# A change to a kernel

A Trainium2 kernel in Tile for eight cores. Each change is traced through the code before it is run; then its result is given, and at the end why.

## The inputs

From the reference program:

~~~python
D_MODEL = 2048
BATCH = 1
SEQ = 256
DEPTH = 2
CTX_LEN = 256
GRID_W = 64
CHUNK = 128
EPS = 1e-6
A_HEADS = 4
A_DIM = 128
A_WIDTH = A_HEADS * A_DIM
B_HEADS = 8
B_KV_HEADS = 2
HEAD_DIM = 128
B_GROUP = B_HEADS // B_KV_HEADS
B_WIDTH = B_HEADS * HEAD_DIM
B_KV_WIDTH = B_KV_HEADS * HEAD_DIM
WINDOW = 128
ROPE_THETA = 10000.0
ROPE_FREQS = HEAD_DIM // 4
C_GROUPS = 4
C_DIM = 128
C_WIDTH = C_GROUPS * C_DIM
MIX_WIDTH = A_WIDTH + B_WIDTH + C_WIDTH
SPLIT_SIZES = (A_WIDTH, A_WIDTH, A_WIDTH, B_WIDTH, B_KV_WIDTH, B_KV_WIDTH, B_WIDTH, C_WIDTH, C_WIDTH)
IN_COLS = 3 * A_WIDTH + 2 * B_WIDTH + 2 * B_KV_WIDTH + 2 * C_WIDTH
NEG_INF = -1e30
kernel_name = "hybrid_gmlp_swa_fnet_diffusion_trunk"
_drawn_inputs = setup_float32
def setup_float32(seed: int = 0) -> dict:
    key = jax.random.key(0)
    ks = jax.random.split(key, 20)
    nrm = jax.random.normal
    f32 = jnp.float32
    return {
        "x": nrm(ks[0], (BATCH, SEQ, D_MODEL), f32),
        "c": nrm(ks[1], (BATCH, D_MODEL), f32),
        "ctx": nrm(ks[2], (BATCH, CTX_LEN, D_MODEL), f32),
        "c_ctx": nrm(ks[3], (D_MODEL,), f32),
        "w_mod": nrm(ks[4], (DEPTH, D_MODEL, 3 * D_MODEL), f32) * D_MODEL ** -0.5,
        "b_mod": nrm(ks[5], (DEPTH, 3 * D_MODEL), f32) * 0.01,
        "g_pre": 1.0 + 0.01 * nrm(ks[6], (DEPTH, D_MODEL), f32),
        "g_post": 1.0 + 0.01 * nrm(ks[7], (DEPTH, D_MODEL), f32),
        "w_in": nrm(ks[8], (DEPTH, D_MODEL, IN_COLS), f32) * D_MODEL ** -0.5,
        "w_out": nrm(ks[9], (DEPTH, MIX_WIDTH, D_MODEL), f32) * MIX_WIDTH ** -0.5,
        "g_sgu": 1.0 + 0.01 * nrm(ks[10], (DEPTH, A_WIDTH), f32),
        "w_sgu": nrm(ks[11], (DEPTH, A_HEADS, CHUNK, CHUNK), f32) * CHUNK ** -0.5,
        "b_sgu": nrm(ks[12], (DEPTH, A_HEADS, CHUNK), f32) * 0.01,
        "sink": nrm(ks[13], (DEPTH, B_HEADS), f32) * 0.5,
        "w_fourier": nrm(ks[14], (DEPTH, C_GROUPS, C_DIM, C_DIM), f32) * C_DIM ** -0.5,
        "b_fourier": nrm(ks[15], (DEPTH, C_GROUPS, C_DIM), f32) * 0.01,
    }
def setup_float32(seed=0):
    import zlib
    import numpy as np
    out = dict(_drawn_inputs(seed))
    spreads = {}
    factors = {'b_mod': 3.051,
     'g_pre': 5.301,
     'g_post': 7.411,
     'g_sgu': 8.0,
     'b_sgu': 8.0,
     'sink': 8.0,
     'b_fourier': 8.0}
    for name, (base, spread) in spreads.items():
        noise = np.random.default_rng([zlib.crc32(name.encode()), seed]).standard_normal(out[name].shape)
        drawn = base * np.exp(spread * noise) if base else spread * noise
        out[name] = __import__('jax').numpy.asarray(drawn.astype(out[name].dtype))
    for name, factor in factors.items():
        out[name] = (out[name] * factor).astype(out[name].dtype)
    return out
def setup_inputs():
    return {k: jnp.asarray(v).astype(jnp.bfloat16) for k, v in setup_float32(0).items()}
~~~

## The kernel

This version passes the check below. Parts that the changes do not touch are left out, as marked.

~~~python
import math
import ml_dtypes
import numpy as np
import concourse.bass as bass
from concourse import mybir
from concourse.libnrt import PhysicalAddress, get_dma_mask_from_physical, logical_to_physical_core_id
BF = mybir.dt.bfloat16
F32 = mybir.dt.float32
FP = mybir.dt.float16
ACT = mybir.ActivationFunctionType
ALU = mybir.AluOpType
AX = mybir.AxisListType
GROUPS = [list(range(8))]
D = 2048
EPS = 1e-6
SCALE = 128 ** -0.5
def input_shard_spec():
    return {"w_out": (None, None, ("core_a", "core_b", "hbm"))}
def _const_blob():
    t = np.arange(256)
    d = np.arange(128)
    freqs = 10000.0 ** (-np.arange(32) / 32.0)
# ... lines 23 to 31 left out
    cc = 2 * np.pi * np.outer(d, d) / 128
# ... lines 33 to 59 left out
def kernel(tc, ins, outs):
# ... lines 61 to 67 left out
    with (
# ... lines 69 to 71 left out
        tc.psum_pool(name="pj", bufs=3) as pj,
        tc.psum_pool(name="tr", bufs=2) as tr,
        tc.psum_pool(name="sc", bufs=3) as scp,
    ):
        def tl(shape, dt, name, tag=None):
            return ap_.tile(shape, dt, name=name, tag=tag or name)
        TS = [slice(0, 256), slice(256, 512)]
        em = [tl([128, 8, 8], F32, f"em{l}") for l in range(2)]
        ev = [tl([128, 8, 2], F32, f"ev{i}") for i in range(3)]
        ey = [[tl([128, 8, 256], BF, f"ey{s}{j}") for j in range(2)] for s in range(2)]
        ess = [tl([128, 8, 2], F32, f"ess{s}") for s in range(2)]
        es2 = [tl([128, 8, 2], F32, f"es2{s}") for s in range(2)]
        hT = tl([128, 2, 8, 512], BF, "hT")
        es1 = [tl([128, 8, 1], F32, f"es1{t}") for t in range(2)]
        eo = [hT[:, 1, 4 * j:4 * j + 4, :].rearrange("p a (b c) -> p (a b) c", c=256) for j in range(2)]
        kraw = [tl([128, 512], FP, f"kraw{l}") for l in range(2)]
        vT = [tl([128, 512], FP, f"vT{l}") for l in range(2)]
        xT = [tl([128, 512], FP, f"xT{l}") for l in range(2)]
        shared = em + ev + ey[0] + ey[1] + ess + es2 + [hT] + es1 + kraw + vT + xT
        blob = tl([128, blob_np.shape[1]], BF, "blob")
        C = lambda n: blob[:, off[n][0]:off[n][1]]
        C16 = lambda n: blob16[:, off16[n][0]:off16[n][1]]
        blob16 = tl([128, blob16_np.shape[1]], FP, "blob16")
        cvec = tl([128, 16, 2], BF, "cvec")
        SYNC = mybir.DependencyInfo(mybir.DependencyClass.Sync, mybir.DependencyReason.DATA)
        window = []
        lim = [4.0]
        def ld(out, in_, cost):
            i = nc.sync.dma_start(out=out, in_=in_)
            while window and sum(c for _, c in window) > lim[0]:
                old = window.pop(0)[0]
                tc.add_manual_dep(i.ins, old.ins.name, SYNC, reason="pace")
            window.append((i, cost))
        xt_in = []
        def load_x(i):
            t = wp.tile([128, D], BF, name=f"xt{i}", tag=f"wi1{i + 1}")
            src = ins["x"] if i < 2 else ins["ctx"]
            ld(t[:], src[0, (i % 2) * 128:(i % 2) * 128 + 128, :], 1.6)
            xt_in.append(t[:])
        wm = {}
        def load_mod(l, j, tag):
            t = wp.tile([128, 16, 256], BF, name=f"wm{l}{j}", tag=tag)
            for q in range(2):
                ld(t[:, 8 * q:8 * q + 8],
                   ins["w_mod"][l, :, bass.ds(pid * 256 + j * D, 256)].rearrange("(p k) c -> p k c", k=16)[:, 8 * q:8 * q + 8], 1.6)
            wm[l, j] = t
        wi = {}
        def load_in(l, blks):
            w = ins["w_in"][l]
            segs = [
                (0, 0, 64, 2560 + (pid // 4) * 128 + (grp % 2) * 256 + par * 64),
                (0, 64, 128, pid * 64 + 4096),
                (1, 0, 64, pid * 64),
                (1, 64, 128, pid * 64 + 512),
                (2, 0, 128, pid * 128 + 1536),
                (3, 0, 128, pid * 128 + 3072),
                (4, 0, 64, pid * 64 + 1024),
                (4, 64, 128, pid * 64 + 4608),
            ]
            for b, lo, hi, o in sorted((q for q in segs if q[0] in blks), key=lambda q: blks.index(q[0])):
                if (l, b) not in wi:
                    wi[l, b] = wp.tile([128, 16, 128], BF, name=f"wi{l}{b}", tag="wi00" if (l, b) == (1, 3) else f"wi{l}{b}")
                n = 1 if hi - lo == 64 else 2
                for q in range(n):
                    ks = slice(q * 16 // n, (q + 1) * 16 // n)
                    ld(wi[l, b][:, ks, lo:hi], w[:, bass.ds(o, hi - lo)].rearrange("(k p) c -> p k c", p=128)[:, ks], 1.46)
        wo = {}
        def load_out(l):
            t = wp.tile([128, 2, 8, 256], BF, name=f"wo{l}")
            w = ins["w_out"][l]
            ld(t[0:64, 0], w[0:512, :].rearrange("(r p) c -> p r c", p=64), 0.8)
            ld(t[64:128, 0], w[1536:2048, :].rearrange("(r p) c -> p r c", p=64), 0.8)
            for q in range(2):
                ld(t[:, 1, 4 * q:4 * q + 4], w[512 + 512 * q:1024 + 512 * q, :].rearrange("(r p) c -> p r c", p=128), 0.8)
            wo[l] = t
        junk = wp.tile([128, D], BF, name="junk", tag="wi10")
        junk2 = wp.tile([128, D], BF, name="junk2", tag="wmC")
# ... lines 149 to 189 left out
        def powr(out, in_, e=nh):
            nc.gpsimd.tensor_tensor(out=out, in0=in_, in1=e, op=ALU.pow)
        ccm = tc.collective(replica_groups=GROUPS, shared_outs=[t[:] for t in shared], sems=30)
        with ccm as cc:
            sems = list(cc.sems)
            def bcast(dst, src, pat="R p f -> S p R f"):
                s = sems.pop(0)
                inc = cc.remote_dma_broadcast_einops(dst, src, remote_sem=s, repeat=pat)
                cc.wait_inc(s, inc, acquire=[dst])
            def arms():
                for arm in tc.SwitchCoreId([mybir.EngineType.Pool], n=512):
                    lg = int(arm.logical)
                    base = lg - lg % 8
                    def phys(r, arm=arm, base=base):
                        p = logical_to_physical_core_id(base + r, arm.node_id_4, trn_type="TRN2")
                        pa = PhysicalAddress.from_phys(p)
                        return pa.rid, pa.pnc, get_dma_mask_from_physical(arm.pa.phys, p)
                    yield lg % 8, phys
            def send_kvx(l, s, kvx):
                sem = sems.pop(0)
                for rank, phys in arms():
# ... lines 211 to 223 left out
                    for t in tr_:
                        cc.remote_dma_fused([t])
                cc.wait_inc(sem, 96, acquire=[kraw[l][:, TS[s]], vT[l][:, TS[s]], xT[l][:, TS[s]]])
            th = tl([128, 16, 2], F32, "th")
            nc.scalar.activation(th[:], cvec[:], ACT.Tanh, scale=0.5)
# ... lines 229 to 233 left out
            vc_p = tr.tile([128, 10], BF, name="vc_p", tag="tr")
# ... lines 235 to 244 left out
            def mod_part(l, js):
                for j in js:
                    ps = tr.tile([128, 2, 4], F32, name="modps", tag="tr")
                    for b in range(2):
                        for k in range(16):
                            nc.tensor.matmul(ps[:, b], lhsT=wm[l, j][:, k, b * 128:b * 128 + 128], rhs=sc[:, k, :],
                                             start=(k == 0), stop=False)
                        nc.tensor.matmul(ps[:, b], lhsT=bm[:, l, j, b * 128:b * 128 + 128], rhs=two[:], start=False, stop=True)
                    nc.vector.tensor_reduce(out=modv[l][:, j], in_=ps[:].rearrange("p b (h s) -> p b s h", h=2), axis=AX.X, op=ALU.add)
            def mod_send(l):
                nc.vector.tensor_copy(pm[l][:, :, 2:4], modv[l][:, 0])
                for b in range(2):
                    nc.vector.tensor_scalar(out=pm[l][:, b, 0:2], in0=modv[l][:, 1, b], scalar1=1.0, scalar2=gpre_f[:, l, b:b + 1],
                                            op0=ALU.add, op1=ALU.mult)
                bcast(em[l][:], pm[l][:].rearrange("p a b -> p (a b)"))
            def gates(l):
                mod_part(l, [2])
                for b in range(2):
                    nc.vector.tensor_scalar(out=gg[l][:, b], in0=modv[l][:, 2, b], scalar1=gpost_f[:, l, b:b + 1], scalar2=None, op0=ALU.mult)
            h0 = tl([128, 16, 512], FP, "h0")
            rsa = tl([128, 4], F32, "rsa")
            rs0 = tl([128, 4], F32, "rs0")
            dgx = tl([128, 4, 128], FP, "dgx")
            H = D // 2
            def xtile(i):
                nc.scalar.activation(junk[:, 0:H], xt_in[i][:, 0:H], ACT.Square, accum_out=rs0[:, i:i + 1])
                nc.vector.scalar_tensor_tensor(out=junk2[:, 0:H], in0=xt_in[i][:, H:D], scalar=1.0, in1=xt_in[i][:, H:D], op0=ALU.mult, op1=ALU.mult,
                                               accum_out=rsa[:, i:i + 1])
                nc.vector.tensor_tensor(out=rs0[:, i:i + 1], in0=rs0[:, i:i + 1], in1=rsa[:, i:i + 1], op=ALU.add)
                nc.vector.tensor_scalar(out=rs0[:, i:i + 1], in0=rs0[:, i:i + 1], scalar1=1.0 / D, scalar2=EPS, op0=ALU.mult, op1=ALU.add)
                powr(rs0[:, i:i + 1], rs0[:, i:i + 1], nh[:, 0:1])
                nc.vector.tensor_scalar(out=dgx[:, i], in0=C16("ident16"), scalar1=rs0[:, i:i + 1], scalar2=None, op0=ALU.mult)
            def xtrans(s):
                for g in range(8):
                    tp = tr.tile([128, 2, 256], F32, name="tp", tag="tr")
                    for kk in range(2):
                        k = g * 2 + kk
                        for t in range(2):
                            nc.tensor.matmul(tp[:, kk, t * 128:t * 128 + 128], lhsT=xt_in[2 * s + t][:, k * 128:k * 128 + 128], rhs=dgx[:, 2 * s + t],
                                             start=True, stop=True)
                    for kk in range(2):
                        k = g * 2 + kk
                        r, b = k // 2, k % 2
                        G = em[0][:, r, b * 4 + s:b * 4 + s + 1]
                        sh = em[0][:, r, b * 4 + 2 + s:b * 4 + 3 + s]
                        if kk % 2 == 0:
                            nc.vector.tensor_scalar(out=h0[:, k, TS[s]], in0=tp[:, kk], scalar1=G, scalar2=sh, op0=ALU.mult, op1=ALU.add)
                        else:
                            nc.scalar.activation(h0[:, k, TS[s]], tp[:, kk], ACT.Identity, bias=sh, scale=G)
            def x_own():
                for i in range(4):
                    nc.gpsimd.tensor_copy(xo[:, i], xt_in[i][:, bass.ds(pid * 256, 256)])
            xoT = tl([128, 2, 512], BF, "xoT")
            wsT = tl([128, 2, 128], BF, "wsT")
# ... lines 299 to 301 left out
            bfh = tl([128, 2], F32, "bfh")
            snf = tl([128, 2], F32, "snf")
            nsnf = tl([128, 2], F32, "nsnf")
            def consts():
                rp_ = tr.tile([128, 260], F32, name="rp_", tag="tr")
                nc.tensor.matmul(rp_[:, 0:258], lhsT=C("ones")[0:1, :], rhs=rw[:, 0:258], start=True, stop=True)
                nc.vector.tensor_scalar(out=gsh[:], in0=vcol[0:64, 8:10], scalar1=0.5, scalar2=None, op0=ALU.mult)
                nc.vector.tensor_scalar(out=bsh[:].rearrange("p l q -> p (l q)"), in0=rp_[0:64, 0:256], scalar1=0.5, scalar2=None, op0=ALU.mult)
                nc.vector.tensor_scalar(out=bfh[64:128], in0=vcol[64:128, 8:10], scalar1=0.5, scalar2=None, op0=ALU.mult)
                nc.vector.tensor_copy(snf[:], rp_[:, 256:258])
                nc.vector.tensor_scalar(out=nsnf[:], in0=rp_[:, 256:258], scalar1=-1.0, scalar2=None, op0=ALU.mult)
                for l in range(2):
                    tp = tr.tile([128, 128], BF, name="tp3", tag="tr")
                    nc.tensor.transpose(tp[:], wsg[:, l], C("ident"))
                    nc.vector.tensor_copy(wsT[:, l], tp[:])
                    fp = tr.tile([128, 128], F32, name="fp", tag="tr")
                    nc.tensor.matmul(fp[:, 0:64], lhsT=C("cc"), rhs=wfo[:, l], start=True, stop=True)
                    nc.tensor.matmul(fp[:, 64:128], lhsT=C("sc"), rhs=wfo[:, l], start=True, stop=True)
                    nc.scalar.mul(fw[:, l], fp[:], 0.5 / math.sqrt(256.0 * 128.0))
                for b in range(2):
                    tp = tr.tile([128, 4, 128], BF, name="tp2", tag="tr")
                    for i in range(4):
                        nc.tensor.transpose(tp[:, i], xo[:, i, b * 128:b * 128 + 128], C("ident"))
                    nc.vector.tensor_copy(xoT[:, b], tp[:].rearrange("p a b -> p (a b)"))
            r2b = [tl([128, 256], F32, f"r2b{s}") for s in range(2)]
            iv2 = [tl([1, 256], BF, f"iv2{s}") for s in range(2)]
            crow = tl([1, 6, 128], BF, "crow")
            def inproj(l, b, s):
                ps = pj.tile([128, 256], F32, name="ps", tag="pj")
                for k in range(16):
                    rhs = h0[:, k, TS[s]] if l == 0 else hT[:, s, k // 2, (k % 2) * 256:(k % 2) * 256 + 256]
                    nc.tensor.matmul(ps[:], lhsT=wi[l, b][:, k, :], rhs=rhs, start=(k == 0), stop=(k == 15 and l == 0))
                if l == 0:
                    return ps
                nc.tensor.matmul(ps[:], lhsT=crow[:, 5 if s else b, :], rhs=iv2[s][:], start=False, stop=True)
                sb = wk.tile([128, 256], FP, name="pjsb", bufs=3)
                nc.vector.tensor_tensor(out=sb[:], in0=ps[:], in1=r2b[s][:], op=ALU.mult)
                return sb
            st_ = {}
            def blk_kvx(l, s):
                p = inproj(l, 0, s)
                if l == 0:
                    kvx = tl([128, 256], FP, f"kvx{s}")
                    nc.scalar.copy(kvx[:], p[:])
                    p = kvx
                send_kvx(l, s, p)
            evi = [0]
            def blk_uv(l, s):
                p = inproj(l, 1, s)
                uv = tl([128, 256], BF, f"uv{l}{s}", tag=f"uv{s}")
                nc.scalar.activation(uv[:], p[:], ACT.Gelu_apprx_tanh)
                st_[l, s, "uv"] = (uv,)
            def blk_v(l, s):
                uv = st_[l, s, "uv"][0]
                vps = tr.tile([128, 2, 64], BF, name="vps", tag="tr")
                for c in range(2):
                    nc.tensor.transpose(vps[:, c], uv[64:128, c * 128:c * 128 + 128], C("ident")[64:128, 64:128])
                vn = tl([128, 2, 64], BF, f"vn{l}{s}", tag=f"vn{s}")
                nc.vector.tensor_copy(vn[:], vps[:])
                vsq = wk.tile([128, 2, 64], F32, name="vsq", bufs=1)
                nc.vector.tensor_tensor(out=vsq[:], in0=vn[:], in1=vn[:], op=ALU.mult)
                ssv = tl([128, 2], F32, f"ssv{l}{s}", tag=f"ssv{s}")
                nc.vector.tensor_reduce(out=ssv[:], in_=vsq[:], axis=AX.X, op=ALU.add)
                nc.vector.tensor_scalar(out=ssv[:], in0=ssv[:], scalar1=1.0 / 512, scalar2=EPS / 8, op0=ALU.mult, op1=ALU.add)
                e = ev[evi[0]]
                evi[0] += 1
                bcast(e[:], ssv[:])
                st_[l, s, "uv"] = (uv, vn, e)
            def rope(src, dst):
                rp = tr.tile([128, 256], F32, name="rp", tag="tr")
                nc.tensor.matmul(rp[:], lhsT=C("rot"), rhs=src, start=True, stop=True)
                t1 = wk.tile([128, 256], F32, name="t1", bufs=1)
                t2 = wk.tile([128, 256], F32, name="t2", bufs=1)
                nc.gpsimd.tensor_tensor(out=t1[:], in0=src, in1=C16("cos16"), op=ALU.mult)
                nc.vector.tensor_tensor(out=t2[:], in0=rp[:], in1=C16("sin16"), op=ALU.mult)
                nc.vector.tensor_tensor(out=dst, in0=t1[:], in1=t2[:], op=ALU.add)
            def blk_q(l, s):
                p = inproj(l, 2, s)
                qT = tl([128, 256], FP, f"qT{l}{s}", tag=f"qT{s}")
                if s == 1:
                    nc.scalar.copy(qT[:], p[:])
                else:
                    if l == 0:
                        q_sb = tl([128, 256], FP, "qsb")
                        nc.scalar.copy(q_sb[:], p[:])
                        p = q_sb
                    rope(p[:], qT[:])
                st_[l, s, "q"] = qT
            def gate(l, b, s, name):
                p = inproj(l, b, s)
                tg = wk.tile([128, 256], F32, name="tg")
                nc.scalar.activation(tg[:], p[:], ACT.Tanh, scale=0.5)
                sg = tl([128, 256], BF, f"{name}{l}{s}", tag=f"{name}{s}")
                nc.vector.scalar_tensor_tensor(out=sg[:], in0=tg[:], scalar=1.0, in1=p[:], op0=ALU.add, op1=ALU.mult)
                return sg
            def blk_ac(l, s):
                sg = gate(l, 4, s, "sgac")
                uv = st_[l, s, "uv"][0]
                usg = tl([64, 256], BF, f"usg{l}{s}", tag=f"usg{s}")
                nc.gpsimd.tensor_tensor(out=usg[:], in0=uv[0:64, :], in1=sg[0:64, :], op=ALU.mult)
                st_[l, s, "ac"] = (sg, usg)
            def blk_b(l, s):
                st_[l, s, "b"] = gate(l, 3, s, "sgb")
            kT = [None, None]
            def kv_ready(l, s):
                if s == 0:
                    k = tl([128, 256], FP, f"kT{l}", tag="kT")
                    rope(kraw[l][:, 0:256], k[:])
                    kT[l] = k
                vkp = tr.tile([128, 2, 128], FP, name="vkp", tag="tr")
                for c in range(2):
                    nc.tensor.transpose(vkp[:, c], vT[l][:, s * 256 + c * 128:s * 256 + c * 128 + 128], C16("ident16"))
                vN = tl([128, 2, 128], FP, f"vN{l}{s}", tag=f"vN{s}")
                nc.vector.tensor_copy(vN[:], vkp[:])
                st_[l, s, "vN"] = vN
            def c_branch(l, s):
                sg, usg = st_[l, s, "ac"]
                yac = tl([128, 256], BF, f"yac{l}{s}", tag=f"yac{s}")
                zp = tr.tile([128, 2, 128], F32, name="zp", tag="tr")
                for c in range(2):
                    nc.tensor.matmul(zp[:, c], lhsT=xT[l][:, s * 256 + c * 128:s * 256 + c * 128 + 128], rhs=fw[:, l], start=True, stop=True)
                zs = tl([128, 2, 128], BF, f"zs{l}{s}", tag=f"zs{s}")
                nc.scalar.copy(zs[:], zp[:])
                yc = scp.tile([128, 256], F32, name="yc", tag="sc")
                n = 0
                for kt in range(2):
                    for half, tab in ((0, "ct"), (1, "st")):
                        nc.tensor.matmul(yc[64:128, :], lhsT=zs[:, kt, half * 64:half * 64 + 64],
                                         rhs=C(tab)[:, kt * 256:kt * 256 + 256], start=(n == 0), stop=(n == 3))
                        n += 1
                nc.vector.scalar_tensor_tensor(out=yac[64:128, :], in0=yc[64:128, :], scalar=bfh[64:128, l:l + 1], in1=sg[64:128, :],
                                               op0=ALU.add, op1=ALU.mult)
                st_[l, s, "yac"] = yac
            def rv_prep(l, s):
                uv, vn, e = st_[l, s, "uv"]
                rv = tl([128, 2], F32, f"rv{l}{s}")
                nc.vector.tensor_reduce(out=rv[:], in_=e[:].rearrange("p r f -> p f r"), axis=AX.X, op=ALU.add)
                powr(rv[:], rv[:], nh[:, 0:2])
                for c in range(2):
                    nc.vector.tensor_scalar(out=vn[:, c], in0=vn[:, c], scalar1=rv[:, c:c + 1], scalar2=None, op0=ALU.mult)
            def a_branch(l, s):
                uv, vn, e = st_[l, s, "uv"]
                sg, usg = st_[l, s, "ac"]
                yac = st_[l, s, "yac"]
                am = scp.tile([64, 2, 128], F32, name="am", tag="sc")
                for c in range(2):
                    nc.tensor.matmul(am[:, c], lhsT=vn[:, c, :], rhs=wsT[:, l], start=True, stop=True)
                t3 = wk.tile([64, 2, 128], BF, name="t3")
                nc.vector.scalar_tensor_tensor(out=t3[:], in0=am[:], scalar=gsh[:, l:l + 1], in1=bsh[:, l:l + 1].to_broadcast([64, 2, 128]),
                                               op0=ALU.mult, op1=ALU.add)
                nc.vector.tensor_tensor(out=yac[0:64, :], in0=t3[:].rearrange("p c q -> p (c q)"), in1=usg[:], op=ALU.mult)
            def attn_s(l, s):
                qT = st_[l, s, "q"]
                nk = 512 if s == 0 else 256
                st = wk.tile([128, 8], F32, name="st", bufs=3)
                Ss, Ps = [], []
                for qb in range(2):
                    S = scp.tile([128, 512], F32, name="S", tag="sc")
                    lhs = qT[:, qb * 128:qb * 128 + 128]
                    nc.tensor.matmul(S[:, 0:256], lhsT=lhs, rhs=kraw[l][:, 256:512], start=True, stop=True)
                    if s == 0:
                        nc.tensor.matmul(S[:, 256:512], lhsT=lhs, rhs=kT[l][:], start=True, stop=False)
                        mo = 384 if qb == 0 else 256
                        nc.tensor.matmul(S[:, mo:mo + 128], lhsT=C("ident"), rhs=C("mask0" if qb == 0 else "mask1"), start=False, stop=True)
                    Ss.append(S)
                for qb in range(2):
                    nc.vector.tensor_reduce(out=st[:, qb:qb + 1], in_=Ss[qb][:, 0:nk], axis=AX.X, op=ALU.max)
                    nc.vector.tensor_scalar(out=st[:, qb:qb + 1], in0=st[:, qb:qb + 1], scalar1=-SCALE, scalar2=nsnf[:, l:l + 1], op0=ALU.mult, op1=ALU.min)
                    P = wk.tile([128, 512], BF, name="P")
                    nc.scalar.activation(P[:, 0:nk], Ss[qb][:, 0:nk], ACT.Exp, bias=st[:, qb:qb + 1], scale=SCALE, accum_out=st[:, 2 + qb:3 + qb])
                    nc.scalar.activation(st[:, 4 + qb:5 + qb], st[:, qb:qb + 1], ACT.Exp, bias=snf[:, l:l + 1])
                    Ps.append(P)
                dgs = []
                for qb in range(2):
                    nc.vector.tensor_tensor(out=st[:, 2 + qb:3 + qb], in0=st[:, 2 + qb:3 + qb], in1=st[:, 4 + qb:5 + qb], op=ALU.add)
                    nc.vector.reciprocal(st[:, 6 + qb:7 + qb], st[:, 2 + qb:3 + qb])
                    dg = wk.tile([128, 128], BF, name="dg")
                    nc.vector.tensor_scalar(out=dg[:], in0=C("half"), scalar1=st[:, 6 + qb:7 + qb], scalar2=None, op0=ALU.mult)
                    dgs.append(dg)
                st_[l, s, "P"] = (Ps, dgs, nk)
            def attn_o(l, s, split):
                Ps, dgs, nk = st_[l, s, "P"]
                pT = tl([128, 4 if s == 0 else 2, 256], BF, f"pT{l}{s}", tag=f"pT{s}")
                vs = [st_[l, 1, "vN"][:, 0], st_[l, 1, "vN"][:, 1]]
                if s == 0:
                    vs += [st_[l, 0, "vN"][:, 0], st_[l, 0, "vN"][:, 1]]
                yb = tl([128, 256], BF, f"yb{l}{s}", tag=f"yb{s}")
                sgb = st_[l, s, "b"]
                def out(qs):
                    w = qs.stop - qs.start
                    ob = scp.tile([128, 256], F32, name="ob", tag="sc")
                    for kt, v in enumerate(vs):
                        nc.tensor.matmul(ob[:, 0:w], lhsT=v, rhs=pT[:, kt, qs], start=(kt == 0), stop=(kt == len(vs) - 1))
                    nc.vector.tensor_tensor(out=yb[:, qs], in0=ob[:, 0:w], in1=sgb[:, qs], op=ALU.mult)
                    bcast(ey[s][1][:, :, qs], yb[:, qs])
                for qb in range(2):
                    pt = scp.tile([128, 4, 128], F32, name="pt", tag="sc")
                    for kt in range(nk // 128):
                        nc.tensor.matmul(pt[:, kt], lhsT=Ps[qb][:, kt * 128:kt * 128 + 128], rhs=dgs[qb][:], start=True, stop=True)
                    qs = slice(qb * 128, qb * 128 + 128)
                    if qb == 0:
                        nc.scalar.copy(pT[:, :, qs], pt[:, 0:nk // 128])
                    else:
                        nc.vector.tensor_copy(pT[:, :, qs], pt[:, 0:nk // 128])
                    if split:
                        out(qs)
                if not split:
                    out(slice(0, 256))
            def tok_ss(sq, dst):
                sp_ = tr.tile([128, 2], F32, name="ssp", tag="tr")
                for c in range(2):
                    for b in range(2):
                        nc.tensor.matmul(sp_[:, c:c + 1], lhsT=sq[:, b, c * 128:c * 128 + 128], rhs=C("ones")[:, 0:1], start=(b == 0), stop=(b == 1))
                nc.vector.tensor_scalar(out=dst, in0=sp_[:], scalar1=1.0 / D, scalar2=EPS / 8, op0=ALU.mult, op1=ALU.add)
            def tok_rms(e, name):
                ms = tl([128, 2], F32, "ms" + name)
                nc.vector.tensor_reduce(out=ms[:], in_=e[:].rearrange("p r f -> p f r"), axis=AX.X, op=ALU.add)
                rr = tl([128, 2], F32, "rr" + name)
                powr(rr[:], ms[:], nh[:, 0:2])
                return ms, rr
            def diag(rr):
                dg4 = wk.tile([128, 2, 128], BF, name="dg4")
                for c in range(2):
                    nc.vector.tensor_scalar(out=dg4[:, c], in0=C("ident"), scalar1=rr[:, c:c + 1], scalar2=None, op0=ALU.mult)
                return dg4
            def tok_bc(rr, rows=128):
                dg4 = diag(rr)
                sb = tr.tile([128, 256], F32, name="ssb", tag="tr")
                nc.tensor.matmul(sb[0:rows, :], lhsT=C("ones")[:, 0:rows], rhs=dg4[:].rearrange("p a b -> p (a b)"), start=True, stop=True)
                return sb
            x1 = {}
            op_ = {}
            def op_mm(s, j):
                for b in range(2):
                    if j == 0:
                        op_[s, b] = pj.tile([128, 256], F32, name="ops", tag="pj")
                    for n in range(8):
                        nc.tensor.matmul(op_[s, b][:], lhsT=wo[0][:, j, n, b * 128:b * 128 + 128], rhs=ey[s][j][:, n, :],
                                         start=(j == 0 and n == 0), stop=(j == 1 and n == 7))
            def op_ss(s):
                sq = wk.tile([128, 2, 256], BF, name="sq")
                az = tl([128, 2, 256], F32, f"az{s}")
                for b in range(2):
                    nc.scalar.activation(sq[:, b], op_[s, b][:], ACT.Square)
                    nc.vector.tensor_scalar(out=az[:, b], in0=op_[s, b][:], scalar1=gg[0][:, b, s:s + 1], scalar2=None, op0=ALU.mult)
                zss = tl([128, 2], F32, f"zss{s}")
                tok_ss(sq, zss[:])
                bcast(ess[s][:], zss[:])
                st_["az", s] = az
            def op_x1(s):
                az = st_["az", s]
                _, rr = tok_rms(ess[s], f"a{s}")
                sb = tok_bc(rr)
                x1s = tl([128, 2, 256], BF, f"x1_{s}")
                hsh = tl([128, 2, 256], BF, f"hsh{s}")
                t4 = wk.tile([128, 2, 256], F32, name="t4")
                nc.vector.tensor_tensor(out=t4[:], in0=az[:], in1=sb[:].unsqueeze(1).to_broadcast([128, 2, 256]), op=ALU.mult)
                nc.vector.tensor_tensor(out=x1s[:], in0=t4[:], in1=xoT[:, :, TS[s]], op=ALU.add)
                for b in range(2):
                    nc.vector.tensor_scalar(out=hsh[:, b], in0=x1s[:, b], scalar1=pm[1][:, b, s:s + 1], scalar2=None, op0=ALU.mult)
                bcast(hT[:, s], hsh[:].rearrange("p b f -> p (b f)"))
                sq2 = wk.tile([128, 2, 256], BF, name="sq")
                nc.scalar.activation(sq2[:], x1s[:], ACT.Square)
                zs2 = tl([128, 2], F32, f"zs2{s}")
                tok_ss(sq2, zs2[:])
                bcast(es2[s][:], zs2[:])
                x1[s] = x1s
            def op_r2(s):
                ms2, rr2 = tok_rms(es2[s], f"b{s}")
                ivc = tl([128, 2], F32, f"ivc{s}")
                sb = tok_bc(rr2)
                nc.scalar.copy(r2b[s][:], sb[:])
                nc.vector.tensor_tensor(out=ivc[:], in0=ms2[:], in1=rr2[:], op=ALU.mult)
                ip = tok_bc(ivc, 1)
                nc.scalar.copy(iv2[s][:], ip[0:1, :])
            def crows():
                shb = tl([128, 16, 2], BF, "shb")
                nc.vector.tensor_copy(shb[:], em[1][:].rearrange("p r (b f) -> p (r b) f", b=2)[:, :, 2:4])
                cp = tr.tile([128, 5, 2], F32, name="cp", tag="tr")
                for b in range(5):
                    for k in range(16):
                        nc.tensor.matmul(cp[:, b], lhsT=wi[1, b][:, k, :], rhs=shb[:, k, :], start=(k == 0), stop=(k == 15))
                cs = tl([128, 5, 2], BF, "cs")
                nc.vector.tensor_copy(cs[:], cp[:])
                cr = tr.tile([1, 6, 128], BF, name="cr", tag="tr")
                for i in range(6):
                    nc.tensor.transpose(cr[:, i], cs[:, 0, 1:2] if i == 5 else cs[:, i, 0:1], C("ident"))
                nc.vector.tensor_copy(crow[:], cr[:])
            def late():
                x1n = tl([128, 2, 256], BF, "x1n")
                for t in range(2):
                    tp = tr.tile([128, 2, 128], BF, name="tp4", tag="tr")
                    for b in range(2):
                        nc.tensor.transpose(tp[:, b], x1[0][:, b, t * 128:t * 128 + 128], C("ident"))
                    nc.vector.tensor_copy(x1n[:, t], tp[:].rearrange("p a b -> p (a b)"))
                gates(1)
                ggb = tl([128, 256], F32, "ggb")
                gp = tr.tile([128, 256], F32, name="gp", tag="tr")
                for b in range(2):
                    gcol = wk.tile([128, 128], BF, name="gcol")
                    nc.vector.tensor_scalar(out=gcol[:], in0=C("ones"), scalar1=gg[1][:, b, 0:1], scalar2=None, op0=ALU.mult)
                    nc.tensor.matmul(gp[:, b * 128:b * 128 + 128], lhsT=gcol[:], rhs=C("ident"), start=True, stop=True)
                nc.vector.tensor_copy(ggb[:], gp[:])
                return x1n, ggb
            ET = mybir.EngineType
            with tc.manual_schedule(engines={ET.PE, ET.DVE, ET.Activation, ET.Pool}):
                mod_part(0, [0, 1])
                mod_send(0)
                xtile(0)
                xtile(1)
                xtile(2)
                xtile(3)
                xtrans(0)
                blk_kvx(0, 0)
                xtrans(1)
                x_own()
                blk_uv(0, 0)
                blk_kvx(0, 1)
                blk_uv(0, 1)
                blk_v(0, 0)
                blk_q(0, 0)
                blk_v(0, 1)
                load_in(1, [3])
                consts()
                kv_ready(0, 0)
                kv_ready(0, 1)
                rv_prep(0, 0)
                blk_ac(0, 0)
                c_branch(0, 0)
                attn_s(0, 0)
                a_branch(0, 0)
                bcast(ey[0][0][:], st_[0, 0, "yac"][:])
                blk_b(0, 0)
                attn_o(0, 0, False)
                rv_prep(0, 1)
                blk_q(0, 1)
                gates(0)
                load_mod(1, 2, "wmC")
                load_out(1)
                mod_part(1, [0, 1])
                mod_send(1)
                op_mm(0, 0)
                blk_ac(0, 1)
                op_mm(0, 1)
                op_ss(0)
                c_branch(0, 1)
                a_branch(0, 1)
                bcast(ey[1][0][:], st_[0, 1, "yac"][:])
                blk_b(0, 1)
                attn_s(0, 1)
                op_x1(0)
                attn_o(0, 1, False)
                crows()
                op_mm(1, 0)
                op_r2(0)
                op_mm(1, 1)
                op_ss(1)
                blk_kvx(1, 0)
                blk_uv(1, 0)
                op_x1(1)
                blk_q(1, 0)
                blk_v(1, 0)
                op_r2(1)
                blk_ac(1, 0)
                rv_prep(1, 0)
                kv_ready(1, 0)
                blk_kvx(1, 1)
                blk_b(1, 0)
                c_branch(1, 0)
                a_branch(1, 0)
                bcast(ey[0][0][:], st_[1, 0, "yac"][:])
                x1n, ggb = late()
                kv_ready(1, 1)
                attn_s(1, 0)
                pss = []
                def fo_mm(t, j):
                    if j == 0:
                        pss.append(pj.tile([128, 256], F32, name="fps", tag="pj"))
                    for n in range(8):
                        nc.tensor.matmul(pss[t][:], lhsT=ey[0][j][:, n, t * 128:t * 128 + 128], rhs=wo[1][:, j, n, :],
                                         start=(j == 0 and n == 0), stop=(j == 1 and n == 7))
                fin_ = []
                def fo_z(t):
                    sq = wk.tile([128, 2, 256], BF, name="sq")
                    ss1 = tl([128, 2], F32, f"ss1{t}")
                    nc.scalar.activation(sq[:, 0], pss[t][:], ACT.Square, accum_out=ss1[:, 0:1])
                    nc.vector.tensor_scalar(out=ss1[:, 1:2], in0=ss1[:, 0:1], scalar1=1.0 / D, scalar2=EPS / 8, op0=ALU.mult, op1=ALU.add)
                    bcast(es1[t][:], ss1[:, 1:2])
                    z = tl([128, 256], F32, f"zg{t}")
                    nc.vector.tensor_tensor(out=z[:], in0=pss[t][:], in1=ggb[:], op=ALU.mult)
                    fin_.append(z)
                def fo_fin(t):
                    r1 = tl([128, 2], F32, f"r1{t}")
                    nc.vector.tensor_reduce(out=r1[:, 0:1], in_=es1[t][:].rearrange("p r f -> p f r"), axis=AX.X, op=ALU.add)
                    powr(r1[:, 1:2], r1[:, 0:1], nh[:, 0:1])
                    fin = tl([128, 256], BF, f"fin{t}")
                    nc.vector.scalar_tensor_tensor(out=fin[:], in0=fin_[t][:], scalar=r1[:, 1:2], in1=x1n[:, t], op0=ALU.mult, op1=ALU.add)
                    fs = sems.pop(0)
                    for rank, phys in arms():
                        rid, pnc, m = phys(0)
                        cc.remote_dma_fused([bass.RemoteDMATransfer(dma_engine_mask=m, srcs=[bass.Src(fin[:])], dsts=[
                            bass.Dst(eo[t][:, rank, :], rid=rid, pnc=pnc, write_sem=fs.sem)])])
                        if rank == 0:
                            cc.wait_inc(fs, 96, acquire=[eo[t]])
                    (nc.sync, nc.scalar)[t].dma_start(out=outs[0][0, t * 128:t * 128 + 128, :], in_=eo[t].rearrange("p r c -> p (r c)"))
                fo_mm(0, 0)
                fo_mm(1, 0)
                attn_o(1, 0, True)
                fo_mm(0, 1)
                fo_z(0)
                fo_mm(1, 1)
# ... lines 713 to 716 left out
~~~

## The check

Each version is built for the chip and then run in the instruction-level simulator with its race detector on. The run must end, and the outputs must be finite and agree with the reference within bounds. A version can fail by a data race, a semaphore race, a deadlock, NaN or inf, wrong values, a read of memory that it has not written, or a refusal by the build. The simulator fills memory that was never written with NaN and refuses most reads of bytes that still belong to an earlier tile. Tile gives a tile its slot at its first write; tiles of one tag take their slots in the order in which the code first writes them, while other ready work may be reordered; a deadlock over slots is found when the kernel is built.

## Change 1, to the kernel above

~~~diff
--- before.py
+++ after.py
@@ -87,7 +87,8 @@
         kraw = [tl([128, 512], FP, f"kraw{l}") for l in range(2)]
         vT = [tl([128, 512], FP, f"vT{l}") for l in range(2)]
         xT = [tl([128, 512], FP, f"xT{l}") for l in range(2)]
-        shared = em + ev + ey[0] + ey[1] + ess + es2 + [hT] + es1 + kraw + vT + xT
+        dump = tl([16, 6, 16], BF, "dump")
+        shared = [dump] + em + ev + ey[0] + ey[1] + ess + es2 + [hT] + es1 + kraw + vT + xT
         blob = tl([128, blob_np.shape[1]], BF, "blob")
         C = lambda n: blob[:, off[n][0]:off[n][1]]
         C16 = lambda n: blob16[:, off16[n][0]:off16[n][1]]
@@ -266,17 +267,19 @@
             rs0 = tl([128, 4], F32, "rs0")
             dgx = tl([128, 4, 128], FP, "dgx")
             H = D // 2
-            def xtile(i):
-                nc.scalar.activation(junk[:, 0:H], xt_in[i][:, 0:H], ACT.Square, accum_out=rs0[:, i:i + 1])
-                nc.vector.scalar_tensor_tensor(out=junk2[:, 0:H], in0=xt_in[i][:, H:D], scalar=1.0, in1=xt_in[i][:, H:D], op0=ALU.mult, op1=ALU.mult,
+            def xss(i):
+                nc.scalar.activation(junk[:, 0:H], xt_in[i][:, 0:H], ACT.Square, scale=D ** -0.5, accum_out=rs0[:, i:i + 1])
+                nc.vector.scalar_tensor_tensor(out=junk2[:, 0:H], in0=xt_in[i][:, H:D], scalar=1.0 / D, in1=xt_in[i][:, H:D], op0=ALU.mult, op1=ALU.mult,
                                                accum_out=rsa[:, i:i + 1])
-                nc.vector.tensor_tensor(out=rs0[:, i:i + 1], in0=rs0[:, i:i + 1], in1=rsa[:, i:i + 1], op=ALU.add)
-                nc.vector.tensor_scalar(out=rs0[:, i:i + 1], in0=rs0[:, i:i + 1], scalar1=1.0 / D, scalar2=EPS, op0=ALU.mult, op1=ALU.add)
+            def xdg(i):
+                nc.vector.scalar_tensor_tensor(out=rs0[:, i:i + 1], in0=rs0[:, i:i + 1], scalar=EPS, in1=rsa[:, i:i + 1], op0=ALU.add, op1=ALU.add)
                 powr(rs0[:, i:i + 1], rs0[:, i:i + 1], nh[:, 0:1])
+            def xdg2(i):
                 nc.vector.tensor_scalar(out=dgx[:, i], in0=C16("ident16"), scalar1=rs0[:, i:i + 1], scalar2=None, op0=ALU.mult)
             def xtrans(s):
                 for g in range(8):
-                    tp = tr.tile([128, 2, 256], F32, name="tp", tag="tr")
+                    pool, tag = ((tr, "tr"), (pj, "pj"), (scp, "sc"), (pj, "pj"))[g % 4]
+                    tp = pool.tile([128, 2, 256], F32, name="tp", tag=tag)
                     for kk in range(2):
                         k = g * 2 + kk
                         for t in range(2):
@@ -287,10 +290,14 @@
                         r, b = k // 2, k % 2
                         G = em[0][:, r, b * 4 + s:b * 4 + s + 1]
                         sh = em[0][:, r, b * 4 + 2 + s:b * 4 + 3 + s]
-                        if kk % 2 == 0:
+                        if g % 2 == 0:
                             nc.vector.tensor_scalar(out=h0[:, k, TS[s]], in0=tp[:, kk], scalar1=G, scalar2=sh, op0=ALU.mult, op1=ALU.add)
                         else:
                             nc.scalar.activation(h0[:, k, TS[s]], tp[:, kk], ACT.Identity, bias=sh, scale=G)
+            def warm(n):
+                w = tr.tile([128, 256], F32, name="warm", tag="tr")
+                for i in range(n):
+                    nc.tensor.matmul(w[:], lhsT=wm[0, 0][:, i % 16, 0:128], rhs=wm[0, 0][:, i % 16, :], start=(i == 0), stop=(i == n - 1))
             def x_own():
                 for i in range(4):
                     nc.gpsimd.tensor_copy(xo[:, i], xt_in[i][:, bass.ds(pid * 256, 256)])
@@ -302,7 +309,7 @@
             bfh = tl([128, 2], F32, "bfh")
             snf = tl([128, 2], F32, "snf")
             nsnf = tl([128, 2], F32, "nsnf")
-            def consts():
+            def const1():
                 rp_ = tr.tile([128, 260], F32, name="rp_", tag="tr")
                 nc.tensor.matmul(rp_[:, 0:258], lhsT=C("ones")[0:1, :], rhs=rw[:, 0:258], start=True, stop=True)
                 nc.vector.tensor_scalar(out=gsh[:], in0=vcol[0:64, 8:10], scalar1=0.5, scalar2=None, op0=ALU.mult)
@@ -310,6 +317,7 @@
                 nc.vector.tensor_scalar(out=bfh[64:128], in0=vcol[64:128, 8:10], scalar1=0.5, scalar2=None, op0=ALU.mult)
                 nc.vector.tensor_copy(snf[:], rp_[:, 256:258])
                 nc.vector.tensor_scalar(out=nsnf[:], in0=rp_[:, 256:258], scalar1=-1.0, scalar2=None, op0=ALU.mult)
+            def const2():
                 for l in range(2):
                     tp = tr.tile([128, 128], BF, name="tp3", tag="tr")
                     nc.tensor.transpose(tp[:], wsg[:, l], C("ident"))
@@ -318,6 +326,7 @@
                     nc.tensor.matmul(fp[:, 0:64], lhsT=C("cc"), rhs=wfo[:, l], start=True, stop=True)
                     nc.tensor.matmul(fp[:, 64:128], lhsT=C("sc"), rhs=wfo[:, l], start=True, stop=True)
                     nc.scalar.mul(fw[:, l], fp[:], 0.5 / math.sqrt(256.0 * 128.0))
+            def const3():
                 for b in range(2):
                     tp = tr.tile([128, 4, 128], BF, name="tp2", tag="tr")
                     for i in range(4):
@@ -334,7 +343,7 @@
                 if l == 0:
                     return ps
                 nc.tensor.matmul(ps[:], lhsT=crow[:, 5 if s else b, :], rhs=iv2[s][:], start=False, stop=True)
-                sb = wk.tile([128, 256], FP, name="pjsb", bufs=3)
+                sb = wk.tile([128, 256], FP, name="pjsb", bufs=4)
                 nc.vector.tensor_tensor(out=sb[:], in0=ps[:], in1=r2b[s][:], op=ALU.mult)
                 return sb
             st_ = {}
@@ -380,13 +389,14 @@
                 qT = tl([128, 256], FP, f"qT{l}{s}", tag=f"qT{s}")
                 if s == 1:
                     nc.scalar.copy(qT[:], p[:])
-                else:
-                    if l == 0:
-                        q_sb = tl([128, 256], FP, "qsb")
-                        nc.scalar.copy(q_sb[:], p[:])
-                        p = q_sb
-                    rope(p[:], qT[:])
+                elif l == 0:
+                    q_sb = tl([128, 256], FP, "qsb")
+                    nc.scalar.copy(q_sb[:], p[:])
+                    p = q_sb
                 st_[l, s, "q"] = qT
+                st_[l, s, "qraw"] = p
+            def rope_q(l):
+                rope(st_[l, 0, "qraw"][:], st_[l, 0, "q"][:])
             def gate(l, b, s, name):
                 p = inproj(l, b, s)
                 tg = wk.tile([128, 256], F32, name="tg")
@@ -422,6 +432,10 @@
                     nc.tensor.matmul(zp[:, c], lhsT=xT[l][:, s * 256 + c * 128:s * 256 + c * 128 + 128], rhs=fw[:, l], start=True, stop=True)
                 zs = tl([128, 2, 128], BF, f"zs{l}{s}", tag=f"zs{s}")
                 nc.scalar.copy(zs[:], zp[:])
+                st_[l, s, "zs"] = (zs, yac)
+            def c_branch2(l, s):
+                sg, usg = st_[l, s, "ac"]
+                zs, yac = st_[l, s, "zs"]
                 yc = scp.tile([128, 256], F32, name="yc", tag="sc")
                 n = 0
                 for kt in range(2):
@@ -479,7 +493,7 @@
                     nc.vector.tensor_scalar(out=dg[:], in0=C("half"), scalar1=st[:, 6 + qb:7 + qb], scalar2=None, op0=ALU.mult)
                     dgs.append(dg)
                 st_[l, s, "P"] = (Ps, dgs, nk)
-            def attn_o(l, s, split):
+            def attn_o(l, s):
                 Ps, dgs, nk = st_[l, s, "P"]
                 pT = tl([128, 4 if s == 0 else 2, 256], BF, f"pT{l}{s}", tag=f"pT{s}")
                 vs = [st_[l, 1, "vN"][:, 0], st_[l, 1, "vN"][:, 1]]
@@ -494,7 +508,7 @@
                         nc.tensor.matmul(ob[:, 0:w], lhsT=v, rhs=pT[:, kt, qs], start=(kt == 0), stop=(kt == len(vs) - 1))
                     nc.vector.tensor_tensor(out=yb[:, qs], in0=ob[:, 0:w], in1=sgb[:, qs], op=ALU.mult)
                     bcast(ey[s][1][:, :, qs], yb[:, qs])
-                for qb in range(2):
+                def pt_(qb):
                     pt = scp.tile([128, 4, 128], F32, name="pt", tag="sc")
                     for kt in range(nk // 128):
                         nc.tensor.matmul(pt[:, kt], lhsT=Ps[qb][:, kt * 128:kt * 128 + 128], rhs=dgs[qb][:], start=True, stop=True)
@@ -503,10 +517,7 @@
                         nc.scalar.copy(pT[:, :, qs], pt[:, 0:nk // 128])
                     else:
                         nc.vector.tensor_copy(pT[:, :, qs], pt[:, 0:nk // 128])
-                    if split:
-                        out(qs)
-                if not split:
-                    out(slice(0, 256))
+                return pt_, out
             def tok_ss(sq, dst):
                 sp_ = tr.tile([128, 2], F32, name="ssp", tag="tr")
                 for c in range(2):
@@ -607,10 +618,19 @@
             with tc.manual_schedule(engines={ET.PE, ET.DVE, ET.Activation, ET.Pool}):
                 mod_part(0, [0, 1])
                 mod_send(0)
-                xtile(0)
-                xtile(1)
-                xtile(2)
-                xtile(3)
+                xss(0)
+                xss(1)
+                xdg(0)
+                xdg2(0)
+                xss(2)
+                xdg(1)
+                xdg2(1)
+                warm(16)
+                xss(3)
+                xdg(2)
+                xdg(3)
+                xdg2(2)
+                xdg2(3)
                 xtrans(0)
                 blk_kvx(0, 0)
                 xtrans(1)
@@ -620,54 +640,67 @@
                 blk_uv(0, 1)
                 blk_v(0, 0)
                 blk_q(0, 0)
+                load_in(1, [3])
                 blk_v(0, 1)
-                load_in(1, [3])
-                consts()
+                const1()
+                blk_ac(0, 0)
+                rope_q(0)
+                blk_b(0, 0)
                 kv_ready(0, 0)
+                const2()
                 kv_ready(0, 1)
-                rv_prep(0, 0)
-                blk_ac(0, 0)
+                blk_q(0, 1)
                 c_branch(0, 0)
                 attn_s(0, 0)
+                rv_prep(0, 0)
+                c_branch2(0, 0)
+                blk_ac(0, 1)
                 a_branch(0, 0)
                 bcast(ey[0][0][:], st_[0, 0, "yac"][:])
-                blk_b(0, 0)
-                attn_o(0, 0, False)
-                rv_prep(0, 1)
-                blk_q(0, 1)
+                pt_, out_ = attn_o(0, 0)
+                pt_(0)
+                pt_(1)
+                blk_b(0, 1)
+                out_(slice(0, 256))
                 gates(0)
                 load_mod(1, 2, "wmC")
                 load_out(1)
                 mod_part(1, [0, 1])
                 mod_send(1)
+                const3()
+                c_branch(0, 1)
                 op_mm(0, 0)
-                blk_ac(0, 1)
+                attn_s(0, 1)
+                rv_prep(0, 1)
                 op_mm(0, 1)
                 op_ss(0)
-                c_branch(0, 1)
+                c_branch2(0, 1)
                 a_branch(0, 1)
                 bcast(ey[1][0][:], st_[0, 1, "yac"][:])
-                blk_b(0, 1)
-                attn_s(0, 1)
+                pt_, out_ = attn_o(0, 1)
+                pt_(0)
+                pt_(1)
+                crows()
+                out_(slice(0, 256))
                 op_x1(0)
-                attn_o(0, 1, False)
-                crows()
                 op_mm(1, 0)
+                op_mm(1, 1)
                 op_r2(0)
-                op_mm(1, 1)
                 op_ss(1)
                 blk_kvx(1, 0)
                 blk_uv(1, 0)
                 op_x1(1)
                 blk_q(1, 0)
                 blk_v(1, 0)
+                kv_ready(1, 0)
+                blk_ac(1, 0)
+                rope_q(1)
                 op_r2(1)
-                blk_ac(1, 0)
+                blk_b(1, 0)
+                blk_kvx(1, 1)
+                c_branch(1, 0)
                 rv_prep(1, 0)
-                kv_ready(1, 0)
-                blk_kvx(1, 1)
-                blk_b(1, 0)
-                c_branch(1, 0)
+                c_branch2(1, 0)
                 a_branch(1, 0)
                 bcast(ey[0][0][:], st_[1, 0, "yac"][:])
                 x1n, ggb = late()
@@ -701,12 +734,20 @@
                         rid, pnc, m = phys(0)
                         cc.remote_dma_fused([bass.RemoteDMATransfer(dma_engine_mask=m, srcs=[bass.Src(fin[:])], dsts=[
                             bass.Dst(eo[t][:, rank, :], rid=rid, pnc=pnc, write_sem=fs.sem)])])
-                        if rank == 0:
-                            cc.wait_inc(fs, 96, acquire=[eo[t]])
+                        if rank:
+                            rid, pnc, m = phys(rank)
+                            for q in range(6):
+                                cc.remote_dma_fused([bass.RemoteDMATransfer(dma_engine_mask=m, srcs=[bass.Src(fin[0:16, 0:16])], dsts=[
+                                    bass.Dst(dump[0:16, q, :], rid=rid, pnc=pnc, write_sem=fs.sem)])])
+                    cc.wait_inc(fs, 96, acquire=[eo[t], dump[:]])
                     (nc.sync, nc.scalar)[t].dma_start(out=outs[0][0, t * 128:t * 128 + 128, :], in_=eo[t].rearrange("p r c -> p (r c)"))
                 fo_mm(0, 0)
                 fo_mm(1, 0)
-                attn_o(1, 0, True)
+                pt_, out_ = attn_o(1, 0)
+                pt_(0)
+                out_(slice(0, 128))
+                pt_(1)
+                out_(slice(128, 256))
                 fo_mm(0, 1)
                 fo_z(0)
                 fo_mm(1, 1)
~~~

### Trace

1. The hunks, in diff order.
- `dump` [16,6,16] BF is added at the head of `shared`.
- `xtile` splits into `xss`, `xdg`, `xdg2`; 1/D moves into the sums.
- `xtrans` rotates its `tp` over tags tr, pj, sc, pj; the evacuating engine follows `g`.
- `warm` adds matmuls on `wm[0, 0]` into a tr tile.
- `consts` splits in three.
- `pjsb` goes from 3 to 4 slots.
- `blk_q` defers rope to `rope_q`.
- `c_branch` splits at `zs`.
- `attn_o` returns closures.
- The schedule is reordered.
- `fo_fin` adds six self-sends per nonzero rank and moves `wait_inc` out of the arm.
- The split tail of `attn_o(1, 0)` is spelled out.

2. RMS arithmetic. `Square` with `scale=D ** -0.5` gives x²/2048 for the first 1024 columns. The vector op computes (x/2048)·x for the rest. `xdg` forms (rs0+EPS)+rsa, which is the old mean plus EPS. Every operand is SBUF with fp32 [128,1] accumulators. For i=0, `xss(0)` precedes `xdg(0)`, and `xdg2(0)` follows the power. For i=3 the order is `xss(3)`, `xdg(3)`, `xdg2(3)`. Both `xdg2(2)` and `xdg2(3)` come after their powers, and all four diagonals precede `xtrans(0)` or `xtrans(1)`. The values agree.

3. Does `xtrans` collide or starve? A `tp` is 2·256·4 = 2048 bytes, one bank; the pools hold 3+2+3 = 8 banks. For g=0 it is tr, read by Vector twice; g=1 is pj, read by Scalar twice; g=2 is sc, Vector; g=7 is pj, Scalar. Each bank now has a single reader engine. In pj the tiles g=1,3,5 fill three slots and g=7 waits for g=1's Scalar reads, which depend only on matmuls already issued and on `em[0]`. `blk_kvx(0, 0)` then takes the next pj slot in the same way. Each matmul is a complete `start=True, stop=True`, so a bank-wide clear of written bits harms no accumulation. No cycle exists.

4. `warm(16)`: the operands are 128 stationary columns and 256 moving columns of `wm[0, 0]`, already read by `mod_part(0, [0, 1])`. Its output [128,256] fp32 is 1 KiB. i=0 starts, i=7 accumulates, i=15 stops. The tile has no reader, so its slot is freed by the last matmul. Could the weight slot belong to another tile already? The tags of the first loads are left out. However, the added reader sits on PE directly after `mod_part`, before any matmul needing a later load, so a later occupant merely waits longer. No cycle follows.

5. Constants. `const1` writes `bfh`, `gsh`, `bsh`, `snf`, `nsnf` before `attn_s(0, 0)`, `c_branch2(0, 0)` and `a_branch(0, 0)`. `const2` writes `wsT` and `fw` before `c_branch(0, 0)`. `const3` writes `xoT` before `op_x1(0)`, and its `xo` came from `x_own()` long before. All names are written before their first read.

6. Rope of q. For l=0, s=0 `qraw` is the SBUF copy `q_sb`; for l=1 it is `sb`, also SBUF, so Pool's `t1` multiply is legal although Pool cannot access PSUM, as the Trainium skill's PSUM page states. `rope_q(0)` precedes `attn_s(0, 0)`, and `rope_q(1)` precedes `attn_s(1, 0)`. The s=1 entry stores a PSUM tile only in the dictionary; nothing reads it.

7. `pjsb` slots in layer 1: kvx(1,0) #1, uv #2, q #3, ac #4, then `rope_q(1)` reads #3, b #5, kvx(1,1) #6. #5 takes slot one after the send of #1; #6 takes slot two after the Gelu. No holder needs a later instruction. With four slots q survives `blk_ac`. The extra slot costs 512 bytes and `dump` 192 before padding; the total cannot be formed, and the growth is small.

8. C branch. `zs` and `yac` come from `c_branch`; `c_branch2` unpacks them and stores `"yac"`. Pairs (0,0), (0,1) and (1,0) each run `blk_ac`, `c_branch`, `c_branch2`, `a_branch`, then the broadcast. `rv_prep` precedes `a_branch` each time. Tag sc at (0,0): S0, S1, yc, then am reuses S0, pt0 reuses S1, pt1 reuses yc, ob reuses am. am waits for the max and Exp of S0, issued in `attn_s` ahead of it. That closes.

9. Attention closures. `pt_` writes pT[:, :, 0:128] by Scalar and 128:256 by Vector. For (0,0), `blk_b(0, 1)` takes a pj tile and `sgb1`, distinct from `sgb0`; `out_` then reads both halves. `blk_b(0, 0)` ran earlier. At (1,0), `out_(slice(0, 128))` reads only what `pt_(0)` wrote. P and dg of (0,0) are consumed before `attn_s(0, 1)` allocates again.

10. Output projections. `op_mm(0, 0)` holds two pj tiles through `attn_s(0, 1)`, which uses only sc, until `op_ss(0)`. No inproj lies between. `op_mm(1, 0)` takes the next two, and `op_r2(0)` between uses tr. Layer 1's `blk_kvx(1, 0)` comes after `op_ss(1)`, with `crow`, `iv2[0]` and `r2b[0]` already written; `blk_kvx(1, 1)` follows `op_r2(1)`.

11. Cross-core waits. `crows` needs `em[1]`, sent by `mod_send(1)` earlier. `kv_ready(1, 0)` now precedes `op_r2(1)`, but the kvx send and the `es2[1]` send are both issued ahead of it on every core. Overwriting `ey[0][0]` in layer 1 still follows statistics that each peer sends only after its layer-0 matmuls. The kvx routing lines are partly left out and unchanged.

12. `fo_fin` counts. Core 0 receives eight fins, and the constant is 96, an average of 12 per sender. A nonzero rank receives only its six sends to itself: 96 needs 16 each. Is that coherent? Equal masks would give 12 each and 72 in all. The masks come from `get_dma_mask_from_physical`, which takes both endpoints, so unequal counts such as four of 16 and four of 8 fit 96. The printed lines do not give the mask sizes, so this remains the largest doubt, with the numbers consistent.

13. `dump` at t=0 and t=1 names the same bytes. Is the rewrite ordered? The DMA page of the Trainium skill says two DMAs on one queue are not ordered without a completion wait. The wait `cc.wait_inc(fs, 96, acquire=[eo[t], dump[:]])` stands before t=1's sends, with `dump` acquired; six disjoint q slots are used within one t. Pool is manually scheduled, so t=0's wait comes before t=1's sends. The source `fin[0:16, 0:16]` was fully written. On rank 0 `dump` is acquired but never read.

14. Does the moved wait still guard `eo`? On rank 0 it stands after its own send and before the output DMA. Other ranks wait for local sends only, so no circular wait appears. `eo[t]` over `hT[:, 1]` is overwritten after all `es1[t]` values, which follow the last layer-1 projection. The number of semaphore pops is unchanged against 30.

15. Forecast: no certain fault was found. The riskiest new access is the repeated self-write of `dump`, closed by the `wait_inc` that acquires it; the uncertain part is 6·16 = 96, where a mismatch would hang the run. A pass is the likelier result.

Verdict before the run: it passes the check (chance of passing: 75 in 100).

### Result

The version failed with a data race.

~~~text
concourse.bass_interp.WorkerRaceCondition: Worker process crashed during simulation: 3 (exit code 1), 4 (exit code 1), 5 (exit code 1), 6 (exit code 1), 7 (exit code 1), 8 (exit code 1)
Worker 3 raised bass_rust.RaceCondition: Multi-core race on dump_141: prior op issued by core 2, current op issued by core 2 (detected on core 2)
WRITE(dump_141) without proper synchronization with prior op WRITE(dump_141) that updates collective_23_88 to 16, but this WRITE only waited on collective_23_88 >= 0.
Prior Instruction I-5835 :  PL RemoteDMAHostgenTriggerAnt out=[dt.bfloat16@dump_141_set:[[96, 16], [1, 16]]] in=[dt.bfloat16@fin0_5795_set:[[256, 16], [1, 16]]] local_sem_update=SyncUpdate(sync_type='semaphore', id=144, ant_name='DMAHOSTGEN1_88', update_mode='sem-add-imm', update_value=16, update_reg=None) dma_engine_masks=[65535] alu_ops=[0] n_srcs=[1] n_dsts=[1] dst_core_ids=[6] dst_routing_ids=[0] dst_write_sems=[124] dst_write_sem_names=['collective_23_88'] src_core_ids=[256] src_read_sems=[256] src_read_sem_names=['']  layer=timed_kernel
Current Instruction I-9051 :  PL RemoteDMAHostgenTriggerAnt out=[dt.bfloat16@dump_141_set:[[96, 16], [1, 16]]] in=[dt.bfloat16@fin1_9011_set:[[256, 16], [1, 16]]] local_sem_update=SyncUpdate(sync_type='semaphore', id=144, ant_name='DMAHOSTGEN1_88', update_mode='sem-add-imm', update_value=16, update_reg=None) dma_engine_masks=[65535] alu_ops=[0] n_srcs=[1] n_dsts=[1] dst_core_ids=[6] dst_routing_ids=[0] dst_write_sems=[126] dst_write_sem_names=['collective_25_88'] src_core_ids=[256] src_read_sems=[256] src_read_sem_names=['']  layer=timed_kernel
Prior Instruction Traceback:
File "kernel.py", line 754, in kernel
fo_fin(0)
File "kernel.py", line 740, in fo_fin
cc.remote_dma_fused([bass.RemoteDMATransfer(dma_engine_mask=m, srcs=[bass.Src(fin[0:16, 0:16])], dsts=[
~~~

## Trying a fix

The prior instruction, I-5835, is a self-send of fo_fin(0): it writes a 16-by-16 block of dump and raises collective_23_88 by 16. The current one, I-9051, has source fin1, so it belongs to fo_fin(1); it writes the same block, carries collective_25_88 and waited on the first semaphore only for >= 0. Change 1 made one dump for both calls. Its acquire orders this core's later local accesses; cc.wait_inc itself executes nothing and does not hold the next remote send, whose Dst is a remote operand. Step 13 took the declaration for a wait. A repair needs either a real Pool wait for 96 or different bytes. Different bytes suffice, since nothing reads dump: one tile per t. Within one t the six q slots are already disjoint, and fin and eo already differ by t.

~~~diff
--- before.py
+++ after.py
@@ -88,6 +88,6 @@
         vT = [tl([128, 512], FP, f"vT{l}") for l in range(2)]
         xT = [tl([128, 512], FP, f"xT{l}") for l in range(2)]
-        dump = tl([16, 6, 16], BF, "dump")
-        shared = [dump] + em + ev + ey[0] + ey[1] + ess + es2 + [hT] + es1 + kraw + vT + xT
+        dump = [tl([16, 6, 16], BF, f"dump{t}") for t in range(2)]
+        shared = dump + em + ev + ey[0] + ey[1] + ess + es2 + [hT] + es1 + kraw + vT + xT
         blob = tl([128, blob_np.shape[1]], BF, "blob")
         C = lambda n: blob[:, off[n][0]:off[n][1]]
@@ -739,6 +739,6 @@
                             for q in range(6):
                                 cc.remote_dma_fused([bass.RemoteDMATransfer(dma_engine_mask=m, srcs=[bass.Src(fin[0:16, 0:16])], dsts=[
-                                    bass.Dst(dump[0:16, q, :], rid=rid, pnc=pnc, write_sem=fs.sem)])])
-                    cc.wait_inc(fs, 96, acquire=[eo[t], dump[:]])
+                                    bass.Dst(dump[t][0:16, q, :], rid=rid, pnc=pnc, write_sem=fs.sem)])])
+                    cc.wait_inc(fs, 96, acquire=[eo[t], dump[t][:]])
                     (nc.sync, nc.scalar)[t].dma_start(out=outs[0][0, t * 128:t * 128 + 128, :], in_=eo[t].rearrange("p r c -> p (r c)"))
                 fo_mm(0, 0)
~~~

Each block of dump[0] and dump[1] is now written at most once per core, so the two calls have no destination bytes in common. The message shows mask 65535 and an increment of 16, so six self-sends give the announced 96. The second tile adds 192 bytes per partition before padding, a small risk to the space total. The run had reached fo_fin(1) on at least the reported core; a hidden fault in the left-out tail or wrong values remains possible. Chance of passing: 85 in 100.

The patched version passed the check.

The run confirms that one `dump` tile per call removes the reported pair, and that the run ends with the announced 96; the patched version was not run on a chip. The patch cures the overlap and adds no order: the writes of the two calls are still unordered. It gives up only 192 more bytes per partition before padding. The two repairs named before the run are not the only ones: the kernel before the change, with the wait in rank 0's arm, needed no `dump` at all.

## Why change 1 failed

The rule, settled from the tools: `cc.wait_inc` executes nothing by default: this core's own later accesses to the acquired buffers wait, and the write that a `cc.remote_dma_fused` send makes at a `bass.Dst` with a `pnc` is not among them even when it targets its own core.

Before the change no `dump` existed, and `eo[0]` and `eo[1]` were separate bytes.

No printed line reads `dump`, so, unless a left-out line does, on a chip either write order leaves the result unchanged; only the checker objects.

The trace in hindsight. Step 13 went wrong. It asked the right question, then closed it with "t=0's wait comes before t=1's sends". The printed call carries no `block_collective=True`, and `dump[0:16, q, :]` shows no `t`, so both facts were available. Step 15 repeated the error by naming that wait as the closing line.

Step 12 called the mask sizes the largest doubt and guessed counts of four 16s and four 8s. The message settles the self-send at 16, so six make 96; the counts of the sends to rank 0 remain unshown. The patched version keeps 96. Step 14's ordering of rank 0's output holds through the acquired buffer `eo[t]`.

To carry over. When a change sends remotely into one buffer from two calls, check that the destination slices differ per call or that something orders the later send after the earlier one's count, such as a wait with `block_collective=True`, because a default `cc.wait_inc` orders this core's own later accesses to the acquired buffer, not later `cc.remote_dma_fused` sends into it whose `bass.Dst` has a `pnc`.
